# A change to a kernel

A Trainium2 kernel in raw Bass. Each change is traced through the code before it is run; then its result is given, and at the end why.

## The inputs

From the reference program:

~~~python
D_MODEL = 1024
BATCH = 1
SEQ = 512
DEPTH = 2
CHUNK = 64
Q_BLOCK = 128
RMS_EPS = 1e-6
ROPE_THETA = 500000.0
MLA_ROPE_THETA = 10000.0
MACARON_WEIGHT = 0.5
N_MOD = 9
D_FF = 2816
FOX_HEADS = 8
FOX_HD = 64
FOX_GATE_BIAS = 3.0
DSA_HEADS = 8
DSA_HD = 64
DSA_ROT = DSA_HD // 4
IDX_HEADS = 4
IDX_HD = 64
IDX_ROT = IDX_HD // 4
DSA_TOPK_MAX = 256
MLA_HEADS = 8
MLA_NOPE = 128
MLA_ROPE = 64
MLA_V = 128
MLA_Q_LORA = 384
MLA_KV_LORA = 256
MLA_DOWN = MLA_Q_LORA + MLA_KV_LORA + MLA_ROPE
HYB_SIZES = (FOX_HEADS * FOX_HD, FOX_HEADS * FOX_HD, FOX_HEADS * FOX_HD, FOX_HEADS,
             DSA_HEADS * DSA_HD, DSA_HEADS * DSA_HD, DSA_HEADS * DSA_HD,
             IDX_HEADS * IDX_HD, IDX_HEADS, IDX_HD)
HYB_IN = sum(HYB_SIZES)
HYB_OUT = FOX_HEADS * FOX_HD + DSA_HEADS * DSA_HD
N_EVEN = (DEPTH + 1) // 2
N_ODD = DEPTH // 2
D_FF_2 = 4 * D_MODEL
EPS = 1e-6
NEG_BIG = -1e30
M_HEADS = 4
M_DIM = D_MODEL // 16
M_WIDTH = M_HEADS * M_DIM
M_CONV = 4
M_CHUNK = 128
def setup_inputs(seed=0):
    out = dict(first_inputs(seed))
    for name, value in second_inputs(seed + 1).items():
        if name != "x":
            out[name + "_2"] = value
    return out
def setup_inputs(seed=0):
    import zlib
    import numpy as np
    out = dict(_drawn_inputs(seed))
    spreads = {}
    factors = {'norm_g': 5.083,
     'fox_b_f': 3.504,
     'mla_q_norm': 8.0,
     'mla_kv_norm': 8.0,
     'mlstm_norm_g_2': 8.0,
     'diff_q_norm_g_2': 7.515,
     'diff_k_norm_g_2': 7.57,
     'diff_subln_g_2': 4.37,
     'hgrn_lb_param_2': 3.283,
     'hgrn_norm_g_2': 8.0}
    for name, (base, spread) in spreads.items():
        noise = np.random.default_rng([zlib.crc32(name.encode()), seed]).standard_normal(out[name].shape)
        drawn = base * np.exp(spread * noise) if base else spread * noise
        out[name] = __import__('jax').numpy.asarray(drawn.astype(out[name].dtype))
    for name, factor in factors.items():
        out[name] = (out[name] * factor).astype(out[name].dtype)
    return out
~~~

## The kernel

This version passes the check below. Parts that the changes do not touch are left out, as marked.

~~~python
import math
from contextlib import ExitStack
import numpy as np
import concourse.bass as bass
from concourse import mybir
F32 = mybir.dt.float32
F32R = mybir.dt.float32r
I32 = mybir.dt.int32
U32 = mybir.dt.uint32
ALU = mybir.AluOpType
ACT = mybir.ActivationFunctionType
AX = mybir.AxisListType
P = 128
T = 512
NB = T // P
# ... lines 16 to 31 left out
DIFF_H = 4
RING = 4
# ... lines 34 to 75 left out
class Chain:
# ... lines 77 to 85 left out
    def __call__(self, ins):
        self.n += 1
        ins.then_inc(self.sem, 1)
        self.eng.wait_ge(self.sem, self.n if self.it is None else self.it * self.per + self.n)
class Place:
    def __init__(self, eng, sems):
        self.eng, self.sems = eng, sems
        self.slab = self.group = self.ada = 0
        self.cut = 0
        self.low = 0
        self.norm = self.sq = self.silu = self.tu = self.ur = 0
        self.rope = self.unit = self.prob = self.head = self.duo = self.slot = 0
# ... lines 98 to 100 left out
    def got(self, name, n=1):
        self.seen[name] = self.seen.get(name, 0) + n
        self.eng.wait_ge(self.sems(name), self.seen[name])
# ... lines 104 to 127 left out
XQ, XK, XO, AQ, AK, HQ, HF, HG, GI, GF, XV, AV, HV, SP = 0, 2, 4, 6, 10, 14, 16, 18, 20, 21, 22, 24, 28, 30
def build(nc, x, small, consts, consts2, pos, adab, w, out):
    with ExitStack() as ctx:
        sems = {}
        def s(name):
            if name not in sems:
                sems[name] = ctx.enter_context(nc.semaphore(name))
            return sems[name]
# ... lines 136 to 146 left out
        wk = sb("wk", [P, 6, T])
        tabs = sb("tabs", [P, 4, T])
        ring = sb("ring", [P, RING, SLAB])
        S = sb("S", [P, 2, T])
# ... lines 151 to 153 left out
        ada_acc = sb("ada_acc", [P, 256])
# ... lines 155 to 173 left out
        u_hi2 = over("u_hi2", [P, DC, T], "wk")
        kv_high = over("kv_high", [P, 2, T], "wk", 4)
        w_lo = over("w_lo", [P, RING, SLAB], "ring")
        w_hi = over("w_hi", [P, 2, SLAB], "S")
        big_r = over("big_r", [P, 32, T], "big")
        posi = big[:, 24, :].bitcast(I32)
        sqa = wk[:, 3, :]
# ... lines 181 to 187 left out
        LP = [ctx.enter_context(nc.psum_tensor(f"LP{i}", [P, 2, T], F32)) for i in range(2)]
        XBS = ctx.enter_context(nc.psum_tensor("XB", [P, 4, T], F32))
        XB = [XBS[:, i, :] for i in range(4)]
        LPF = [t[:, :, :].rearrange("p a b -> p (a b)") for t in LP]
        sel40 = nc.alloc_sbuf_tensor_at("sel40", [P, T], F32R, offset=place["ada_in"] + 4 * (NCONST2 + T))
        selw = cst2[:, NCONST2 + 2 * T:NCONST2 + 2 * T + 32]
        seld = cst2[:, NCONST2 + 2 * T + 32:NCONST2 + 2 * T + 78]
        def half_sums(i, rows):
            return seld[:, 6 - 2 * i:6 - 2 * i + rows]
        def full_sums(i, rows):
            return selw[:, 21 - i:21 - i + rows]
        def halves_of(i):
            return sel40[0:40, i * P:(i + 1) * P]
        def qk_rows(i, r=slice(0, 40)):
            return big[r, 26 + i, :]
        def qk_parts(i, r=slice(0, 40)):
# ... lines 204 to 210 stand in the diff
        def memory_step(n):
            return n % 2, n // 2
        def gate_row(i):
            return big[0:4, (GI, GF)[i], :] if i < 2 else tmp[0:4, (i - 2) // 2, T * (i % 2):T * (i % 2) + T]
        def gate_rest(i):
            return big[32 * i:32 * i + 4, 27 + i, :]
        RQ, RKV = tabs[:, 0, :], tabs[:, 1, :]
        def latent_root(i, b=0, n=NB):
            return st[:, 16 + 4 * i + b:16 + 4 * i + b + n]
        def latent_high(c):
            return big_r[:, KN + c, :] if c < CKV else kv_high[:, c - CKV, :]
# ... lines 222 to 224 left out
        OD = [tabs[:, 0:3, :].rearrange("p a b -> p (a b)").rearrange("p (j t) -> p j t", j=2),
              wk[:, 0:3, :].rearrange("p a b -> p (a b)").rearrange("p (j t) -> p j t", j=2)]
        def cc(name, a=0, n=None):
            t, (o, wd) = (cst, COFF[name]) if name in COFF else (cst2, COFF2[name])
            return t[:, o + a:o + (wd if n is None else a + n)]
# ... lines 230 to 240 left out
        def cum_tile(hh):
            return big[:, IQ + hh - 4, :] if hh >= 4 else (rt[:, :], rstd[:, :], tabs[:, 0, :], tabs[:, 1, :])[hh]
# ... lines 243 to 247 left out
        masks = wk[:, 4, 0:2 * P]
# ... lines 249 to 257 left out
        def ones_row(rows, n=T):
            return cc("ones", 0, 1)[rows, :].to_broadcast([rows.stop - rows.start, n])
        def sp_(name, a=0, n=1):
            return sm[:, SOFF[name][0] + a:SOFF[name][0] + a + n]
        def blk(b):
            return slice(b * P, (b + 1) * P)
        def half(i):
            return slice(64 * (i % 2), 64 * (i % 2) + 64)
# ... lines 266 to 270 left out
        xv, av, hv = vals(XV, 256), vals(AV, T), vals(HV, 256)
# ... lines 272 to 304 left out
        def w_high(q, width):
            if HIGH_HOME[q]:
                c = HIGH_HOME[q][0]
                return big_r[:, c:c + 4, :].rearrange("p a b -> p (a b)")[:, 0:width]
            return w_hi[:, q % 2, 0:width]
        def mixed_high(name, c):
            if name == "hybo":
                return big_r[:, FQ + c if c < 4 else DQ + c - 4, :]
            return big_r[:, QN + c if name == "mlao" else AV + c, :]
# ... lines 314 to 400 left out
        def _(pe):
            pl = Place(pe, s)
            def mm(o, lhsT, rhs, start=True, stop=True):
                return pe.matmul(o, lhsT=lhsT, rhs=rhs, start=start, stop=stop)
# ... lines 405 to 487 left out
            def fill_heads(n, times):
                if times and pl.head + n // NB > 1:
                    pe.wait_ge(s("o_taken"), pl.head + n // NB - 1)
# ... lines 491 to 545 left out
            def hidden_src(n, per=1):
                first, high, low = pl.low, big_r[:, 0:n, :], big_r[:, n:2 * n, :]
# ... lines 548 to 567 left out
            def diff_attention(l, score, val, beside):
                n_units = DIFF_H * NB
                u0, p0, h0 = 2 * l * n_units, pl.prob, pl.head
                for n in range(n_units + 3):
                    if n < n_units:
                        hh, qb = divmod(n, NB)
                        for m in range(2):
# ... lines 575 to 577 left out
                            score(hh, m, qb, XB[k % 3]).then_inc(s("diff_scores"), 1)
# ... lines 579 to 588 left out
                    if n >= 3:
                        i = n - 3
                        hh, qb = divmod(i, NB)
                        if qb == 0 and h0 + hh >= 2:
                            pe.wait_ge(s("o_taken"), h0 + hh - 1)
# ... lines 594 to 600 left out
            def attention(heads, score, val, hd):
# ... lines 602 to 605 left out
                for n in range(n_units + 3):
                    if n < n_units:
                        hh, qb = divmod(n, NB)
# ... lines 609 to 611 left out
                        score(hh, qb, XB[k % 2]).then_inc(s("scores_done"), 1)
# ... lines 613 to 621 left out
                    if n >= 3:
                        i = n - 3
                        hh, qb = divmod(i, NB)
                        k, g = p0 + i, h0 + hh // per
                        if i % (per * NB) == 0 and g >= 2:
                            pe.wait_ge(s("o_taken"), g - 1)
# ... lines 628 to 660 left out
            def index_products(first):
# ... lines 662 to 664 left out
                for n in range(first, first + 2):
# ... lines 666 to 668 left out
                    mm(idx_bank(n), big[half(i), IQ + i // 2, blk(qb)],
                       big[half(i), IK, 0:(qb + 1) * P]).then_inc(s("idx_done"), 1)
# ... lines 671 to 705 left out
            def duo_attention(pairs, scores, val, beside=None):
                n_steps = pairs * NB
                for n in range(n_steps + 3):
# ... lines 709 to 724 left out
                    if n >= 3:
                        k, (g, qb) = pl.duo + n - 3, divmod(n - 3, NB)
                        if qb == 0 and pl.head + g >= 2:
                            pe.wait_ge(s("o_taken"), pl.head + g - 1)
# ... lines 729 to 754 left out
            pe.wait_ge(s("o_taken"), pl.head)
# ... lines 756 to 810 left out
            pe.wait_ge(s("o_taken"), pl.head)
# ... lines 812 to 815 left out
            for l in range(DEPTH):
# ... lines 817 to 830 left out
                def qk_spread(i):
# ... lines 832 to 835 left out
                    mm(XB[0 if i in (5, 7) else 3][:, :], halves_of(i % 4), qk_parts(i // 4)).then_inc(s("qk_spread"), 1)
# ... lines 837 to 856 left out
                def amid_slab(k):
# ... lines 858 to 865 left out
                    if k == 7:
# ... lines 867 to 869 left out
                        for b in range(NB):
                            last = mm(XB[1][:, 4 * b:4 * b + 4], gate_row(3)[:, blk(b)], cc("ident")[0:4, 0:4])
# ... lines 872 to 884 left out
                def diff_score(hh, m, qb, bank):
                    return mm(bank[:, 0:(qb + 1) * P], big[half(m), AQ + hh, blk(qb)],
                              big[half(m), AK + hh, 0:(qb + 1) * P])
                def far_levels(n):
                    if n == 0:
                        pl.got("z_ready")
                        for cp in range(2):
                            for b in range(2):
                                for j in range(2):
                                    z = Z[half(j), cp, :]
# ... lines 895 to 897 left out
                    if n in (2, 4):
# ... lines 899 to 902 left out
                        for b in range(2):
                            for j in range(2):
                                z = Z[half(j), 2 + cp, :]
                                last = mm(LP[1][:, j, b * 256:b * 256 + 256], z[:, blk(b)], z[:, 256:T])
                        last.then_inc(s("far_mm"), 1)
                    if n == 6:
                        pe.wait_ge(s("far_taken"), 3 * l + 3)
                        for cp in range(2):
                            for b in range(NB):
                                v = [hv[:, b, 64 * (2 * cp + j):64 * (2 * cp + j) + 64] for j in range(2)]
                                for j in range(2):
                                    last = mm(LP[1][half(j), cp, blk(b)], v[j], AD[:, 2 * cp + j, blk(b)],
                                              start=b == 0, stop=b == NB - 1)
                                if b < NB - 1:
                                    o = (0, 384, 640)[b]
                                    for j in range(2):
                                        mm(LP[1][half(j), cp, (b + 1) * P:T], v[j],
# ... lines 920 to 922 left out
                def memory_scores(n):
                    cp, b = memory_step(n)
                    if n >= 2:
                        pe.wait_ge(s("ms_ready"), u0 + n - 1)
                    for j in range(2):
                        last = mm(LP[(n + 1) % 2][:, j, 0:T - b * P], big[half(j), XK + cp, blk(b)],
                                  big[half(j), XQ + cp, b * P:T])
                    last.then_inc(s("mqk_done"), 1)
                def spread_gate_rows(heads):
                    for i, hh in enumerate(heads):
                        last = mm(LP[1][:, i, :], cc("ident")[0:4, hh:hh + 1].to_broadcast([4, P]), gate_row(1))
                    last.then_inc(s("g_ready"), 1)
                def beside_maps(n):
# ... lines 936 to 942 left out
                    if n == 13:
                        pe.wait_ge(s("g_taken"), 2 * l + 2)
                        pl.got("em_rows")
                        for b in range(NB):
                            last = mm(LP[1][:, 0, 4 * b:4 * b + 4], gate_row(0)[:, blk(b)], cc("ident")[0:4, 0:4])
                        last.then_inc(s("em_cols"), 1)
                    if n == 16:
                        pe.wait_ge(s("em_taken"), l + 1)
                        pl.got("conv_silu", 4)
                        memory_scores(0)
# ... lines 953 to 956 left out
                diff_attention(l, diff_score, lambda hh, b: av[:, b, blk(hh)], beside_maps)
                def weighted(n):
                    cp, b = memory_step(n)
                    pe.wait_ge(s("ms_ready"), u0 + n + 1)
                    sn = (S, ET)[n % 2]
                    for j in range(2):
                        hh = 2 * cp + j
                        mm(XB[cp][half(j), b * P:T], xv[:, b, 64 * hh:64 * hh + 64], sn[:, j, 0:T - b * P],
                           start=b == 0, stop=b == NB - 1)
                    for j in range(2):
                        rows = slice(32 * (2 * cp + j), 32 * (2 * cp + j) + 32)
                        last = mm(XB[2][rows, b * P:T], cc("ones", 0, 32), sn[:, j, 0:T - b * P],
                                  start=b == 0, stop=b == NB - 1)
                    last.then_inc(s("m_out"), 1)
                def mix_sum(i, square):
                    for b in range(NB):
                        o = 8 * b + i
                        if i < DIFF_H:
                            last = mm(XB[3][:, o:o + 1], square[:, blk(b)], cc("ones", 0, 1))
# ... lines 976 to 1003 stand in the diff
                    if n >= 4:
                        mix_spread(n - 4)
                mix_spread(5)
                src = mixed(f"wo{l}")
                def out_products(k, chunks):
                    slab, group = pl.slab + k, pl.group + k
                    slot, p = slab % RING, group % 2
                    high, rest = w_high(pl.cut + k, DC * 256), w_lo[:, slot, :]
# ... lines 1012 to 1017 left out
                    for c in chunks:
                        u_high, u_rest = src(c)
                        for f in range(2):
                            o, cols = LP[p][:, f, :], slice(c * 256 + f * P, c * 256 + f * P + P)
# ... lines 1022 to 1026 left out
                out_products(0, range(2, 5))
                pl.got("den_copied")
                for b in range(NB):
                    last = pe.transpose(XB[2][:, blk(b)], E[:, 0, blk(b)], cc("ident"))
                last.then_inc(s("den_cols"), 1)
                out_products(0, range(5, DC))
                pl.got("num_squared")
                for b in range(NB):
                    for cp in range(2):
# ... lines 1036 to 1041 stand in the diff
                    for b in range(NB):
                        for j in range(2):
                            last = mm(XB[2 + cp][half(j), blk(b)], mem_col(cp, j, b).to_broadcast([P, 64]), cc("ident"))
                last.then_inc(s("num_spread"), 1)
                out_products(1, range(6, DC))
                out_products(0, range(2))
                out_products(1, range(2))
                for k in (2, 3):
                    out_products(k, (2, 3, 4, 5, 6, 7, 0, 1))
# ... lines 1051 to 1059 left out
        def _(act):
# ... lines 1061 to 1075 left out
            def high_mixed(name, c, n=1):
# ... lines 1077 to 1079 left out
                else:
                    f(big_r[:, AV + c:AV + c + n, :], u[:, c:c + n, :], ACT.Copy).then_inc(s("mix_high"), n)
# ... lines 1082 to 1109 left out
            def late_chunk(c, gains, twice):
                f(u_hi2[:, c, :], h[:, c, :], ACT.Copy, scale=gains[:, c:c + 1]).then_inc(s("u_high"), 1)
# ... lines 1112 to 1126 left out
            def late_rms(gains, per=1, cut_at=(7,), twice=False):
                act.wait_ge(s("total_ready"), pl.seen.get("total_ready", 0))
                for c in range(DC - 2 if twice else 0, DC):
# ... lines 1130 to 1133 left out
                    late_chunk(c, gains, twice)
# ... lines 1135 to 1346 left out
            for l in range(DEPTH):
# ... lines 1348 to 1352 left out
                def squares_of(k, it):
                    k += 1
                    if 1 <= k < 5:
# ... lines 1356 to 1359 left out
                        gains = sp_("qn", l) if k < 3 else key_gain(l)
# ... lines 1361 to 1418 left out
                def square_head(g, home):
                    act.wait_ge(s("o_taken"), o0 + g + 1)
                    f(home, u[:, 2 + g, :], ACT.Square).then_inc(s("mix_squared"), 1)
                def memory_exp(n):
# ... lines 1423 to 1426 left out
                    for j in range(2):
                        hh = 2 * cp + j
                        f(E[:, 2 * (n % 2) + j, 0:T - b * P], Z[:, hh, b * P:T], ACT.Exp,
                          bias=tokw[:, 4 * b + hh:4 * b + hh + 1]).then_inc(s("me_done"), 1)
                def beside_maps(n):
# ... lines 1432 to 1440 left out
                    if n == 16:
                        square_head(2, wk[:, 2, :])
                        act.wait_ge(s("probs_done"), pl.prob + DIFF_H * NB - 1)
# ... lines 1444 to 1449 left out
                for n in range(2, 2 * NB):
                    memory_exp(n)
                    high_quarter(pl.cut + (n - 1) // 4, (n - 1) % 4)
                    if n == 2:
                        pl.got("mix_summed")
                        f(mix_col(0), XB[3][:, 0:32], ACT.Sqrt, scale=1.0 / P, bias=cc("eps")).then_inc(s("mix_root"), 1)
                    if n >= 5:
                        act.wait_ge(s("mix_scaled"), 6 * l + n - 4)
                        high_mixed(f"wo{l}", n - 3)
                high_quarter(pl.cut + 1, 3)
                act.wait_ge(s("mix_scaled"), 6 * l + 4)
# ... lines 1461 to 1487 left out
        def _(gp):
            pl = Place(gp, s)
            def rest(q, it=0):
                slab, width = CUT_SLABS[q]
                gp.wait_ge(s("w_high"), at(normal_cuts(q), it, RING))
                gp.tensor_tensor(w_lo[:, slab % RING, 0:width], ring[:, slab % RING, 0:width],
                                 w_high(q, width).bitcast(F32), ALU.subtract).then_inc(s("w_cut"), 1)
# ... lines 1495 to 1656 left out
        def _(dve):
            pl = Place(dve, s)
            link = Chain(dve, s("vector_chain"))
            tt, ts, stt = dve.tensor_tensor, dve.tensor_scalar, dve.scalar_tensor_tensor
            def ada_acc_(a, it, amid=None, slot=0):
# ... lines 1662 to 1668 left out
                if 1 < a <= UP0:
                    dve.wait_ge(s("ada_acc"), sum(b < a for b in by_dve))
# ... lines 1671 to 1673 left out
                for c in range(1, DC):
# ... lines 1675 to 1678 left out
                    ins = stt(ada_acc[:, :] if c == DC - 1 and a < UP0 else part, wv[:, c * 256:(c + 1) * 256],
# ... lines 1680 to 1682 left out
                if a >= UP0:
# ... lines 1684 to 1686 left out
                    ins = dve.tensor_reduce(o, turned.rearrange("p (j t) -> p j t", t=32), AX.X, ALU.add)
                ins.then_inc(s(done), 1)
# ... lines 1689 to 1695 left out
            def take(name, body, before=None):
                n = WIDTH[name][0]
                n_ada = beside(pl, name)
                def one(k, it):
# ... lines 1700 to 1715 left out
            def dyn(t, k, it, step, n):
                a = step * k
                return slice(a, a + n) if isinstance(it, int) else bass.ds(it * step * RING + a, n)
            def root_total():
                dve.wait_ge(s("rt_ready"), pl.norm + 1)
                pl.norm += 1
                dve.reciprocal(root4(0, NB), rt4).then_inc(s("rstd_ready"), 1)
            def quarter_rest(q, i):
                slab, width = CUT_SLABS[q]
                pl.got("wo_high")
                ins = tt(quarter(w_lo[:, slab % RING, :], i), quarter(ring[:, slab % RING, :], i),
                         quarter(w_high(q, width), i).bitcast(F32), ALU.subtract)
                if i == 3:
                    ins.then_inc(s("wo_cut"), 1)
            def rest_mixed(name, c):
                pl.got("mix_high")
                tt(u_lo[:, c, :], u[:, c, :], mixed_high(name, c).bitcast(F32), ALU.subtract).then_inc(s("mix_cut"), 1)
# ... lines 1733 to 1746 left out
            def scale_in(dst, gains, high=None, shift=None, rooted=False):
# ... lines 1748 to 1752 left out
                for c in range(DC):
                    stt(dst[:, c, :], h[:, c, :], gains[:, c:c + 1], XB[0][:, :], ALU.mult, ALU.mult)\
                        .then_inc(s("u_scaled"), 1)
                for c in range(DC) if high is not None else ():
                    pl.got("u_high")
                    full, part = u[:, c, :], high[:, c, :].bitcast(F32)
                    if shift is None:
                        ins = tt(u_lo[:, c, :], full, part, ALU.subtract)
                    else:
                        ins = stt(u_lo[:, c, :], full, mod[:, shift + c:shift + c + 1], part, ALU.add, ALU.subtract)
                    ins.then_inc(s("u_ready"), 1)
                pl.tu += DC
            def late_input(gains, twice=False):
                norm_passed(DC - 3 if pl.wo else DC - 2)
                pl.wo = False
                for c in range(DC):
                    pl.got("u_high")
                    stt(u_lo[:, c, :], h[:, c, :], gains[:, c:c + 1], u_hi2[:, c, :].bitcast(F32), ALU.mult, ALU.subtract)\
# ... lines 1771 to 1773 left out
                if twice:
                    link(dve.reciprocal(first4, rt4))
                    link(tt(mean4, first4, first4, ALU.mult))
                    stt(mean4, XB[1][:, NB:2 * NB], 1.0 / D, mean4, ALU.mult, ALU.mult).then_inc(s("second_mean"), 1)
                    pl.got("second_root")
                    link(dve.reciprocal(mean4, mean4))
                    tt(root4(0, NB), mean4, first4, ALU.mult).then_inc(s("rstd_ready"), 1)
                else:
                    dve.reciprocal(root4(0, NB), rt4).then_inc(s("rstd_ready"), 1)
                pl.got("rstd_spread")
                link(dve.tensor_copy(R, XB[0][:, :]))
            def over_two(row, rows=P):
                return row.unsqueeze(1).to_broadcast([rows, 2, T])
# ... lines 1787 to 1798 left out
            def cut_hidden(k, it, p, first, per, product):
# ... lines 1800 to 1804 left out
                ts(big_r[:, dyn(big, k, it, per, per), :], o, 1.0, None, ALU.mult).then_inc(s("h_high"), 1)
            def hidden(k, it, p):
                dve.wait_ge(s("silu_done"), at(pl.silu + k + 1, it, RING))
                cut_hidden(k, it, p, pl.low, 1, lambda o:
                           tt(o, tmp[:, p, 0:T].unsqueeze(1), LP[p][:, 1:2, :], ALU.mult))
            def position_table(i):
# ... lines 1811 to 1819 left out
                for freq, quarter in ((("invf16", 0), ("invf16", 1), ("invf64", 0), ("invf64", 1))[i],):
# ... lines 1821 to 1823 left out
                    link(ts(x2, x2, MAGIC, None, ALU.add))
                    link(ts(x2, x2, MAGIC, None, ALU.subtract))
                    link(stt(x1, x2, -C1, x1, ALU.mult, ALU.add))
                    link(stt(x1, x2, -C2, x1, ALU.mult, ALU.add))
                    link(stt(x1, x2, -C3, x1, ALU.mult, ALU.add))
                    link(ts(x1, x1, math.pi / 2 * quarter, -3.1415925, ALU.add, ALU.max))
                    ts(o, x1, 3.1415925, None, ALU.min).then_inc(s("ang_ready"), 1)
                    dve.wait_ge(s("ang_ready"), i + 1)
            def second_block_constants():
# ... lines 1833 to 1838 stand in the diff
                link(dve.tensor_copy(selw[:, 21:22], cc("ones", 0, 1)))
                link(ts(seld, cc("blk64", 0, 46), 0.0, None, ALU.mult))
                for r in (0, 32):
                    link(dve.tensor_copy(seld[:, 6 + r:8 + r], selw[:, 6:8]))
                link(ts(sel40[0:40, :], cc("causal")[0:40, :], 0.0, None, ALU.mult))
                for r in (0, 32):
                    link(dve.tensor_copy(sel40[r:r + 8, :].rearrange("p (i t) -> p i t", t=64),
                                         cc("ident", r, 8)[r:r + 8, :].unsqueeze(2).to_broadcast([8, 8, 64])))
                link(ts(gate_w[:, :, 0:64], gate_flat, 1.0, None, ALU.mult))
                link(tt(gate_w[:, :, 64:128], gate_flat, gate_w[:, :, 0:64].bitcast(F32), ALU.subtract))
# ... lines 1849 to 1854 left out
                for l in range(DEPTH):
                    ins = tt(st[:, 18 + 2 * l:20 + 2 * l], lb[:, 2 * l:2 * l + 2], st[:, 16:18], ALU.subtract)
                ins.then_inc(s("second_raw"), 1)
                pl.got("second_exp")
                link(tt(st[:, 26:28], st[:, 22:24], st[:, 24:26], ALU.add))
                link(dve.reciprocal(st[:, 28:30], st[:, 26:28]))
                for l in range(DEPTH):
                    link(tt(st[:, 30 + 2 * l:32 + 2 * l], st[:, 22 + 2 * l:24 + 2 * l], st[:, 28:30], ALU.mult))
                link(tt(st[:, 34:36], st[:, 30:32], st[:, 30:32], ALU.subtract))
                link(tt(st[:, 36:38], st[:, 30:32], st[:, 32:34], ALU.add))
                link(tt(st[:, 36:38], st[:, 36:38], st[:, 30:32], ALU.subtract))
# ... lines 1866 to 1874 left out
                for l in range(DEPTH):
                    init = 0.8 - 0.6 * math.exp(-0.3 * l)
                    link(tt(st[:, 50 + l:51 + l], st[:, 47 + 2 * l:48 + 2 * l], st[:, 46 + 2 * l:47 + 2 * l], ALU.subtract))
                    link(ts(st[:, 50 + l:51 + l], st[:, 50 + l:51 + l], -init, None, ALU.add))
            def ffn(l, j, up, down):
                mod_in(l, j)
                if up == "gu00":
                    link(tt(quads[:, :], cc("ident", 0, 32), cc("ident", 32, 32), ALU.add))
                    link(tt(quads[:, :], quads[:, :], cc("ident", 64, 32), ALU.add))
                    link(tt(quads[:, :], quads[:, :], cc("ident", 96, 32), ALU.add))
                    ada_acc_(UP0, 0)
                    pl.slot = 1
                def add(k, it, p):
                    at_ = dyn(h, k, it, 1, 1)
                    o, g = h[:, at_, :], gate[:, at_]
                    stt(o, LP[p][:, 0:1, :], g, o, ALU.mult, ALU.add).then_inc(s(f"lin_taken{p}"), 1)
# ... lines 1891 to 1894 left out
                for part in "ab":
                    take(up + part, hidden)
                    pl.silu += FC // 2
                    pl.low += FC // 2
# ... lines 1899 to 1903 left out
            def residual(l, j, name):
                mod_gate(l, j, 1.0)
                def add(k, it, p):
                    for i in range(2):
                        c = 2 * k + i
                        ins = stt(h[:, c, :], LP[p][:, i, :], gate[:, c:c + 1], h[:, c, :], ALU.mult, ALU.add)
                    ins.then_inc(s(f"lin_taken{p}"), 1)
                take(name, add, lambda k: squares_before(k, False))
                pl.wo = True
            def plain(dst0):
                def body(k, it, p):
                    ts(big[:, bass.ds(it * 2 * RING + 2 * k + dst0, 2) if not isinstance(it, int)
                           else slice(dst0 + 2 * k, dst0 + 2 * k + 2), :], LP[p][:, :, :],
# ... lines 1917 to 1934 left out
            def diff_attention(l, dst, lam, beside):
                n_units = DIFF_H * NB
                u0, p0, h0 = 2 * l * n_units, pl.prob, pl.head
                def out_of(g):
                    dve.wait_ge(s("pv_done"), p0 + (g + 1) * NB)
                    dve.tensor_copy(u[:, dst + g, :], LP[0][:, (h0 + g) % 2, :]).then_inc(s("o_taken"), 1)
                for n in range(n_units + 3):
                    if n < n_units:
                        W = (n % NB + 1) * P
                        for m in range(2):
# ... lines 1945 to 1948 left out
                            dve.tensor_tensor_reduce(
                                out=S[:, m, 0:W], in0=XB[k % 3][:, 0:W], in1=cc("causal", T - W, W), scale=1.0,
# ... lines 1951 to 1967 left out
            def attention(heads, scale, hd, mask, dst, beside):
# ... lines 1969 to 1971 left out
                def out_of(g):
                    dve.wait_ge(s("pv_done"), p0 + (g + 1) * per * NB)
                    dve.tensor_copy(u[:, dst + g, :], LP[0][:, (h0 + g) % 2, :]).then_inc(s("o_taken"), 1)
# ... lines 1975 to 2000 left out
            def duo_attention(pairs, bias, dst, beside=None):
                n_steps = pairs * NB
                def out_of(g):
                    dve.wait_ge(s("pv_duo"), pl.duo + (g + 1) * NB)
                    dve.tensor_copy(u[:, dst + g, :], LP[0][:, (pl.head + g) % 2, :]).then_inc(s("o_taken"), 1)
# ... lines 2006 to 2047 left out
            def gates_high():
# ... lines 2049 to 2052 left out
                stt(hyb_row(2), hyb_row(0), -1.0, hyb_row(0), ALU.mult, ALU.max).then_inc(s("gate_abs"), 1)
# ... lines 2054 to 2058 left out
            def index_sums(first):
                for n in range(first, first + 2):
# ... lines 2061 to 2065 left out
                    stt(sc, idx_bank(n), iwc, before, ALU.mult, ALU.add).then_inc(s("idx_used"), 1)
# ... lines 2067 to 2123 left out
            def gate_tile(hh, qb, W):
                if qb == 0:
                    dve.wait_ge(s("cum_taken"), hh + 1)
# ... lines 2127 to 2145 left out
            def latents(k, it, p):
                pl.got("latent_squared")
                for i, (c, g) in enumerate((((0, sp_("q_norm", 0)), (1, sp_("q_norm", 1))),
                                            ((2, sp_("q_norm", 2)), (3, sp_("kv_norm", 0))),
                                            ((4, sp_("kv_norm", 1)), (KR, 1.0)))[k]):
                    ins = ts(big[:, c, :], LP[p][:, i, :], g, None, ALU.mult)
                ins.then_inc(s(f"lin_taken{p}"), 1)
            def latent_recip(i):
                pl.got("latent_root")
                dve.reciprocal(latent_root(i), latent_root(i)).then_inc(s("latent_recip"), 1)
# ... lines 2156 to 2159 left out
            def scaled(dst0, tile):
                def body(k, it, p):
                    tt(big[:, dst0 + 2 * k:dst0 + 2 * k + 2, :], LP[p][:, :, :],
                       tile.unsqueeze(1).to_broadcast([P, 2, T]), ALU.mult).then_inc(s(f"lin_taken{p}"), 1)
# ... lines 2164 to 2180 left out
            def values_taken(k, it, p):
                tt(mv[k], LPF[p].rearrange("p (t c) -> p t c", c=256),
                   latent_root(1).unsqueeze(2).to_broadcast([P, NB, 256]), ALU.mult).then_inc(s(f"lin_taken{p}"), 1)
# ... lines 2184 to 2198 left out
            for l in range(DEPTH):
# ... lines 2200 to 2210 left out
                def gates_begin():
                    link(ts(gate_row(3), gate_row(1), sp_("gateb", 2 * l + 1)[r4, :], None, ALU.add))
                    link(ts(gate_row(2), gate_row(3), 0.0, None, ALU.min))
                    stt(gate_row(4), gate_row(3), -1.0, gate_row(3), ALU.mult, ALU.max).then_inc(s("gate_abs"), 1)
# ... lines 2215 to 2237 left out
                def qk_recip(i):
                    pl.got("qk_summed")
                    r, low = slice(0, 40), slice(32, 40)
# ... lines 2241 to 2254 left out
                def recurrence_gates():
                    pl.got("h_sig")
                    for cp in range(2):
                        c = 2 * l + cp
                        lbc, olb = st[:, 34 + c:35 + c], st[:, 38 + c:39 + c]
                        ins = ts(big[:, HF + cp, :], big[:, HF + cp, :], olb, lbc, ALU.mult, ALU.add)
                    ins.then_inc(s("h_f"), 1)
                    for cp in range(2):
                        c = 2 * l + cp
                        ins = ts(big[:, SP + cp, :], big[:, SP + cp, :], st[:, 38 + c:39 + c], None, ALU.mult)
                    ins.then_inc(s("h_k"), 1)
# ... lines 2266 to 2270 left out
                def exponents(step):
# ... lines 2272 to 2276 left out
                    tt(X[:, :, 1, :], Bv[:, :, 1, :], ref, ALU.subtract).then_inc(s("x_ready"), 1)
                def take_level(step):
                    for cp in range(2):
# ... lines 2280 to 2283 left out
                        if step == 0:
                            ins = tt(ad, m, bk, ALU.mult)
                        else:
                            dve.wait_ge(s("level_taken"), k - 1)
                            ins = dve.copy_predicated(ad, m.bitcast(U32), bk)
                        ins.then_inc(s("level_taken"), 1)
                def conv(c):
# ... lines 2291 to 2295 left out
                    for d in (1, 2, 3):
                        ins = stt(y[:, d:T], xx[:, 0:T - d], tap[3 - d], y[:, d:T], ALU.mult, ALU.add)
                        if d < 3:
                            link(ins)
                    ins.then_inc(s("conv_raw"), 1)
                def in_taken(k, it, p):
# ... lines 2302 to 2305 left out
                    def scale_stream(chunks):
                        for i in chunks if l == 0 else ():
                            stt(h[:, i, :], h[:, i, :], sp_("final_g", i), XB[3][:, :], ALU.mult, ALU.mult)
# ... lines 2309 to 2344 left out
                per_token = root4(0, NB).unsqueeze(2).to_broadcast([P, NB, 256])
# ... lines 2346 to 2355 left out
                def far_taken(n):
                    if n == 1:
                        pl.got("far_mm")
                        for cp in range(2):
                            o = OD[cp].rearrange("p j (i t) -> p j i t", t=P)[:, :, 0:6:5, :]
                            i = LP[1][:, :, 256 * cp:256 * cp + 256].rearrange("p j (i t) -> p j i t", t=P)
                            ins = dve.tensor_copy(o, i)
                        ins.then_inc(s("far_taken"), 1)
# ... lines 2364 to 2372 left out
                def gate_diagonal(n):
# ... lines 2374 to 2377 left out
                    tt(g, g, cc("tri").unsqueeze(1).to_broadcast([P, 2, P]), ALU.add).then_inc(s("g_diag"), 1)
                def memory_weights(n):
# ... lines 2380 to 2384 left out
                    stt((S, ET)[n % 2][:, :, 0:W], LP[(n + 1) % 2][:, :, 0:W], 0.125, E[:, 2 * (n % 2):2 * (n % 2) + 2, 0:W],
# ... lines 2386 to 2391 left out
                    if n == 15:
                        pl.got("em_cols")
                        dve.tensor_copy(em_cols, LP[1][:, 0, 0:16]).then_inc(s("em_taken"), 1)
                    if n == 17:
                        memory_weights(0)
                diff_attention(l, 2, st[:, 50 + l:51 + l], beside_maps)
                link(ts(st[:, 52:53], sp_("subln", l), 1.0 - init, None, ALU.mult))
                pl.got("h_g")
                pl.got("o_sigmoid")
# ... lines 2401 to 2421 stand in the diff
                        rest_mixed(f"wo{l}", n - 4)
# ... lines 2423 to 2428 stand in the diff
                link(tt(mem_cols, mem_cols, den, ALU.max))
                link(stt(mem_cols, mem_cols, RMS_EPS, mem_cols, ALU.mult, ALU.mult))
                pl.got("num_summed")
                stt(mem_cols, XB[3][:, 0:16], 1.0 / P, mem_cols, ALU.mult, ALU.add).then_inc(s("num_rows"), 1)
                pl.got("num_squared")
                link(stt(u[:, 0:2, :], XBS[:, 0:2, :], sp_("mnorm", l), big[:, XO:XO + 2, :], ALU.mult, ALU.mult))
                pl.got("num_root")
                dve.reciprocal(mem_cols, mem_cols).then_inc(s("num_recip"), 1)
                pl.got("num_spread")
                tt(u[:, 0:2, :], u[:, 0:2, :], XBS[:, 2:4, :], ALU.mult).then_inc(s("mix_ready"), 1)
                pl.got("mix_high", 2)
                tt(u_lo[:, 0:2, :], u[:, 0:2, :], big_r[:, AV:AV + 2, :].bitcast(F32), ALU.subtract)\
# ... lines 2441 to 2447 left out
                def square(k, it, p):
                    if pl.low + k >= 2:
                        dve.wait_ge(s("h_cut"), at(pl.low + k - 1, it, RING))
                    o = tmp[:, p, :].rearrange("p (a b) -> p a b", a=2)
                    stt(o, LP[p][:, :, :], 0.0, over_two(R), ALU.max, ALU.mult).then_inc(s(f"lin_taken{p}"), 1)
                    dve.wait_ge(s("silu_done"), at(pl.silu + k + 1, it, RING))
                    ts(big_r[:, dyn(big, k, it, 2, 2), :], o, 1.0, None, ALU.mult).then_inc(s("h_high"), 1)
# ... lines 2455 to 2457 left out
                for part in "ab":
                    take(f"up{l}{part}", square)
                    pl.silu += 8
                    pl.low += 8
                    take(f"down{l}{part}", add1)
GROUPS = 4 * (FC + 2 * DC) + 18 + 3 + 6 + 4 + 4 + 4 + DEPTH * (10 + 4 + 4 + 16 + 2 * DC)
def _const_table(lam):
# ... lines 2465 to 2472 left out
    put("ident", np.eye(P))
    put("ones", np.ones((P, P)))
    put("blk64", (i[:, None] // 64 == i[None, :] // 64) * 1.0)
    for name, half in (("rot16", 8), ("rot64", 32)):
        r = np.zeros((P, P))
        for b in (0, 64):
            for k in range(half):
                r[b + half + k, b + k] = -1.0
                r[b + k, b + half + k] = 1.0
# ... lines 2482 to 2484 left out
    put("causal", m)
# ... lines 2486 to 2495 left out
    for name, rot, theta in (("invf16", 16, 500000.0), ("invf64", 64, 10000.0)):
        half = rot // 2
        f = np.exp(np.float32(-math.log(theta) * 2.0) * np.arange(half, dtype=np.float32) / np.float32(rot))
        col = np.zeros((64, 1), np.float32)
        col[:half, 0] = f
        col[half:rot, 0] = f
        put(name, np.concatenate([col, col]))
    put("eps", np.full((P, 1), RMS_EPS))
    half = 8
    inv = np.float32(500000.0) ** (-np.arange(half, dtype=np.float32) / half)
    ang = t.astype(np.float32)[None, :] * inv[:, None].astype(np.float32)
    cos, sin = np.ones((64, T)), np.zeros((64, T))
    for k in (0, half):
        cos[k:k + half] = np.cos(ang.astype(np.float64))
        sin[k:k + half] = np.sin(ang.astype(np.float64))
# ... lines 2511 to 2513 left out
    for cp in range(2):
        for half in range(2):
            sel[2 * cp + half, cp * P + 64 * half:cp * P + 64 * half + 64] = 1.0
# ... lines 2517 to 2603 left out
    got = r.results[0]["out"]
    return np.ascontiguousarray(got.transpose(1, 0, 2).reshape(D, T).T)[None]
~~~

## The check

Each version is built for the chip and then run in the instruction-level simulator with its race detector on. The run must end, and the outputs must be finite and agree with the reference within bounds. A version can fail by a data race, a semaphore race, a deadlock, NaN or inf, wrong values, a read of memory that it has not written, or a refusal by the build. The simulator fills memory that was never written with NaN and refuses most reads of bytes that still belong to an earlier tile.

## Change 1, to the kernel above

~~~diff
--- before.py
+++ after.py
@@ -204,7 +204,11 @@
             return big_r[r, 29 - i, :]
         def mix_col(i, b=None, n=1):
             return ada_acc[:, 0:32] if b is None else ada_acc[:, 8 * b + i:8 * b + i + n]
+        mix_factors = ada_acc[:, 64:224].rearrange("p (b j) -> p b j", j=40)
+        mix_parts = big_r[0:40, HV, :]
         em_cols, mem_cols = ada_acc[:, 32:48], ada_acc[:, 48:64]
+        def mix_bank(i):
+            return LP[0][:, 0, :] if i == 5 else XB[3][:, :]
         def mem_col(cp, j, b):
             o = 4 * b + 2 * cp + j
             return mem_cols[:, o:o + 1]
@@ -976,28 +980,34 @@
                         else:
                             last = mm(XB[3][:, o:o + 2], square[:, blk(b)], selw[:, 6:8])
                     return last
+                def mix_turn():
+                    pl.got("mix_recip")
+                    for b in range(NB):
+                        last = mm(XB[3][0:40, blk(b)], mix_factors[:, b, :], cc("ident"))
+                    last.then_inc(s("mix_spread"), 1)
                 def mix_spread(i):
                     if i == 0:
                         pl.got("mix_recip")
-                    else:
+                    elif i < 5:
                         pe.wait_ge(s("mix_scaled"), 6 * l + i)
-                    for b in range(NB):
-                        if i < DIFF_H:
-                            last = mm(XB[3][:, blk(b)], mix_col(i, b).to_broadcast([P, P]), cc("ident"))
-                        for j in range(2) if i >= DIFF_H else ():
-                            last = mm(XB[3][half(j), blk(b)], mix_col(2 * i - 4 + j, b).to_broadcast([P, 64]), cc("ident"))
-                    last.then_inc(s("mix_spread"), 1)
+                    one = sel40[0:40, 64 * i:64 * i + 1].to_broadcast([40, P]) if i < DIFF_H else halves_of(i - 2)
+                    mm(mix_bank(i), one, mix_parts).then_inc(s("mix_spread"), 1)
+                weighted(0)
+                pe.wait_ge(s("o_taken"), pl.head)
+                memory_scores(1)
                 pl.got("mix_squared", 4)
                 for cp in range(2):
                     mix_sum(4 + 2 * cp, tabs[:, cp, :])
-                for hh in range(3):
+                mix_sum(0, wk[:, 0, :])
+                memory_scores(2)
+                for hh in (1, 2):
                     mix_sum(hh, wk[:, hh, :])
-                pe.wait_ge(s("o_taken"), pl.head)
-                memory_scores(1)
-                weighted(0)
+                weighted(1)
                 pl.got("mix_squared")
                 mix_sum(3, tabs[:, 2, :]).then_inc(s("mix_summed"), 1)
-                for n in range(2, 2 * NB + 1):
+                for n in range(3, 2 * NB + 1):
+                    if n == 4:
+                        mix_turn()
                     if n < 2 * NB:
                         memory_scores(n)
                     weighted(n - 1)
@@ -1036,6 +1046,7 @@
                         o = 4 * b + 2 * cp
                         last = mm(XB[3][:, o:o + 2], Z[:, cp, blk(b)], selw[:, 6:8])
                 last.then_inc(s("num_summed"), 1)
+                pe.wait_ge(s("mix_scaled"), 6 * (l + 1))
                 out_products(1, range(2, 6))
                 pl.got("num_recip")
                 for cp in range(2):
@@ -1833,6 +1844,7 @@
                 dve.wait_ge(s("const2_in"), 16 * (1 + 2 * DEPTH))
                 tt(gain[:, :], sp_("final_g", 0, DC), sp_("norm1", 0, DC), ALU.mult).then_inc(s("gain_ready"), 1)
                 link(ts(cc("causal"), cc("causal"), -1.0, None, ALU.mult))
+                link(ts(ada_acc[:, 64:224], cc("causal", 0, 160), 0.0, None, ALU.mult))
                 link(ts(selw, cc("blk64", 0, 32), 0.0, None, ALU.mult))
                 link(ts(selw[:, 6:7], cc("blk64", 0, 1), 2.0, None, ALU.mult))
                 link(ts(selw[:, 7:8], cc("blk64", 64, 1), 2.0, None, ALU.mult))
@@ -2401,21 +2413,31 @@
                 def mix_scale(i):
                     pl.got("mix_spread")
                     gains = st[:, 52:53] if i < DIFF_H else sp_("hnorm", l)
-                    stt(u[:, 2 + i, :], u[:, 2 + i, :], gains, XB[3][:, :], ALU.mult, ALU.mult)\
+                    stt(u[:, 2 + i, :], u[:, 2 + i, :], gains, mix_bank(i), ALU.mult, ALU.mult)\
                         .then_inc(s("mix_scaled"), 1)
                     if i >= DIFF_H:
                         dve.wait_ge(s("mix_scaled"), 6 * l + i + 1)
                         cp = i - DIFF_H
                         tt(u[:, 6 + cp, :], u[:, 6 + cp, :], big[:, HG + cp, :], ALU.mult).then_inc(s("h_gated"), 1)
                 for n in range(1, 2 * NB + 1):
+                    if n == 4:
+                        low = slice(32, 40)
+                        pl.got("mix_spread")
+                        link(ts(mix_parts, XB[3][0:40, :], 1.0, None, ALU.mult))
+                        tt(mix_parts[low, :], XB[3][low, :], mix_parts[low, :].bitcast(F32), ALU.subtract)\
+                            .then_inc(s("mix_recip"), 1)
                     if n < 2 * NB - 1:
                         gate_diagonal(n + 1)
                     if n < 2 * NB:
                         memory_weights(n)
-                    quarter_rest(pl.cut + (n - 1) // 4, (n - 1) % 4)
+                    if n <= 4:
+                        quarter_rest(pl.cut, n - 1)
                     if n == 3:
                         pl.got("mix_root")
-                        dve.reciprocal(mix_col(0), mix_col(0)).then_inc(s("mix_recip"), 1)
+                        roots = mix_col(0).rearrange("p (b i) -> p b i", i=8)
+                        for o in (0, 32):
+                            ins = dve.reciprocal(mix_factors[:, :, o:o + 8], roots)
+                        ins.then_inc(s("mix_recip"), 1)
                     if n >= 4:
                         mix_scale(n - 4)
                     if n >= 6:
@@ -2423,6 +2445,8 @@
                 mix_scale(5)
                 for c in (5, 6, 7):
                     rest_mixed(f"wo{l}", c)
+                for i in range(4):
+                    quarter_rest(pl.cut + 1, i)
                 dve.wait_ge(s("den_cols"), l + 1)
                 den = XB[2][:, 0:T:32]
                 link(stt(mem_cols, den, -1.0, em_cols, ALU.mult, ALU.max))
~~~

### Trace

1. The diff, hunk by hunk.
   - Helpers: `mix_factors` is columns 64:224 of `ada_acc` as [128, 4, 40]. `mix_parts` is `big_r[0:40, HV, :]`. `mix_bank(i)` is LP[0] half 0 for i = 5, else XB[3].
   - PE: new `mix_turn` (four matmuls into XB[3] rows 0:40). `mix_spread` now multiplies a selector from `sel40` by `mix_parts`. `weighted(0)`, `memory_scores(1)`, `memory_scores(2)` and `weighted(1)` move among the `mix_sum` calls, and the loop starts at n = 3.
   - PE: a wait on `mix_scaled` 6(l+1) before `out_products(1, range(2, 6))`.
   - Vector constants: columns 64:224 of `ada_acc` are zeroed.
   - Vector: `mix_scale` reads `mix_bank(i)`. At n = 4 it writes `mix_parts` and increments `mix_recip`. The reciprocal writes two groups of `mix_factors`. The second slab's `quarter_rest` calls move after the loop.

2. Shapes and first writes of `mix_factors`. The view has 160 columns, four blocks of 40. The reciprocals fill offsets 0:8 and 32:40 of each block. Offsets 8:32 come from `link(ts(ada_acc[:, 64:224], cc("causal", 0, 160), 0.0, None, ALU.mult))`. `mix_col(0)` is columns 0:32, and `em_cols` and `mem_cols` are 32:64, so nothing overlaps. Are all 32 root inputs written? `mix_sum` for 0 to 3 fills offset i, and calls 4 and 6 fill two columns each, so all eight offsets per block are written. This closes.

3. Arithmetic. `mm(XB[3][0:40, blk(b)], mix_factors[:, b, :], cc("ident"))` gives factors transposed, [40, 128]. Rows 0:8 hold the factors, rows 32:40 hold them again, and 8:32 are zero. The vector engine then writes the rounded value to rows 0:40 and the residual to 32:40. `sel40` has ones in rows r and 32 + r over columns 64r to 64r + 63. For i = 2, column 128 picks row 2. For i = 4, `halves_of(2)` is columns 256:384, rows 4 and 5 for the two halves. Values are right if `mix_parts` survives.

4. XB[3] order. ACT reads `XB[3][:, 0:32]` for the root; DVE waits `mix_root`, then increments `mix_recip`; PE's `mix_turn` waits `mix_recip`. DVE reads XB[3] only after `pl.got("mix_spread")`, and its second `mix_recip` gates `mix_spread(0)`. Spread i, for i from 1 to 4, waits `mix_scaled` 6l + i, so the bank has been read. The counts match: seven `mix_spread` per layer against one plus six `got` calls, and two `mix_recip` against two. This closes.

5. Does the reordering block? `weighted(0)` needs `ms_ready` u0 + 1, given by `memory_weights(0)` at n = 17 of `beside_maps`. `memory_scores(2)` needs the same value. `weighted(1)` needs u0 + 2, from DVE's trip n = 1, which needs `memory_scores(1)`, already issued, and ACT's exponent. DVE's n = 3 needs `mix_root`, hence `mix_summed`, which PE reaches after `weighted(1)`. No cycle appears in the printed lines.

6. LP[0] for spread 5. `memory_scores(7)` wrote LP[(7 + 1) % 2] = LP[0]. PE's `weighted(7)` waits `ms_ready` u0 + 8, after DVE has read it. Against the following `out_products(0, range(2, 5))`, the bank depends on the parity of `pl.group`, and lines 1012–1017 are left out, so nothing is settled there. The added wait protects the k = 1 group.

7. Who else owns the bytes of `mix_parts`? The constants line gives AV = 24, HV = 28, SP = 30, so `mix_parts` is chunk 28, rows 0:40. The old tenant, `hv`, is read by PE in the far levels, issued during `diff_attention`. DVE's write comes after the mix products of later PE work (`mix_turn`), so those matmuls are earlier on PE, which starts and completes matmuls in order. That side closes.

8. The next tenant. `mixed_high` returns `big_r[:, QN + c if name == "mlao" else AV + c, :]` for names other than "hybo", so for `wo{l}` chunk c sits at 24 + c. Chunk 4 is therefore 24 + 4 = 28, exactly HV. The ACT writer agrees: `f(big_r[:, AV + c:AV + c + n, :], u[:, c:c + n, :], ACT.Copy)`. Does that write come before the last read of `mix_parts`?

9. ACT's loop is `for n in range(2, 2 * NB)`, n = 2 to 7. At n ≥ 5 it waits `mix_scaled` 6l + n − 4 and calls `high_mixed(f"wo{l}", n - 3)`.
   - n = 5: wait 6l + 1, chunk 2, big chunk 26.
   - n = 6: wait 6l + 2, chunk 3, big chunk 27.
   - n = 7: wait 6l + 3, chunk 4, big chunk 28, all 128 partitions.
   
   The diff leaves these lines alone.

10. PE's reads of chunk 28. `mix_spread(3)` is at n = 7 and waits `mix_scaled` 6l + 3, the same value ACT waits for. `mix_spread(4)` at n = 8 waits 6l + 4, and `mix_spread(5)` has no n but follows the loop; by the `elif i < 5` it has no `mix_scaled` wait. All three read `mix_parts`.

11. Could another edge hold ACT back until spread 5 is done? DVE's `mix_scale(2)` at its n = 6 brings the count to 6l + 3 (three scales, i = 0, 1, 2). ACT's only printed wait after that is satisfied. Its `memory_exp(7)` stands before the copy and feeds `memory_weights(7)`, so it cannot wait on a later spread without blocking DVE's n = 7, where `mix_scale(3)` follows. No increment by PE after spread 3 is waited for before the copy. Does PE instead wait for the copy? The `mix_high` consumer is DVE's `rest_mixed(…, n - 4)`, which takes chunk 4 at n = 8, after `mix_scale(4)`, so spreads 3 and 4 are not behind it. Write and reads are unordered both ways.

12. In the old text the spreads took `mix_col(i, b)` from `ada_acc`, so chunk 28 was free at that point. Engines are independent processors, as the Trainium skill's big-picture page says, and unsynchronised access to the same memory is a real hazard. Here ACT writes rows 0:40 of chunk 28 while PE may read them in spread 3, and likely before spread 4, so that the selectors would then multiply u's chunk 4 values.

13. Remaining places. The moved `quarter_rest` calls take `wo_high` in order, and `wo_cut` for the first slab is still given at i = 3, n = 4. The residual `tt` has one PSUM and one SBUF input at rows 32:40, a legal start. The zeroing of `ada_acc` comes in the second block's setup, after `const2_in`, whose table sits in the `ada_in` place.

14. Weighing. The chunk 28 overlap rests on printed indices and waits on both sides, in each layer, with no ordering edge. The race detector should report ACT's copy against PE's `mix_spread` reads before any output is compared. Wrong values are the secondary consequence, and the LP[0] parity is only a possibility. The forecast is a data race on `big_r[0:40, 28, :]`.

Verdict before the run: it fails with a data race (chance of passing: 4 in 100).

### Result

The version failed with a data race.

~~~text
RaceCondition: Single-core race (core 0)
READ(big_r_83) without proper synchronization with prior op WRITE(big_r_83) which is Activation instruction #780, but this READ is only synchronized with Activation instructions through #774.
Prior Instruction I-17067 : ACT Activation wait:S[mix_scaled]>=3 out=[dt.float32r@big_r_83_set+14336:[[16384, 128], [1, 512]]] in=[dt.float32@u_50_set+2048:[[4096, 128], [1, 512]], 0, 1, 0] func=ActivationFunctionType.Copy  update:S[mix_high]++1
Current Instruction I-10873 :  PE Matmult wait:S[mix_scaled]>=3 out=[dt.float32@XB_set+1536:[[2048, 128], [1, 512]]] in=[dt.float32r@big_r_83_set+14336:[[16384, 40], [1, 512]], dt.float32r@sel40_85_set+192:[[512, 40], [0, 128]]] start_tensor_calc=True stop_tensor_calc=True tile_size=(64, 128) tile_position=(0, 0)  update:S[mix_spread]++1
~~~

## Trying a fix

Steps 8 to 11 found it: Activation #780 is the copy of chunk 4 into byte 14336, chunk 28, and the PE read is spread 3 of `mix_parts`; both wait `mix_scaled` 3. The copy must follow spread 5, so ACT needs the seventh `mix_spread` of the layer.

~~~diff
--- before.py
+++ after.py
@@ -1467,4 +1467,6 @@
                     if n >= 5:
                         act.wait_ge(s("mix_scaled"), 6 * l + n - 4)
+                        if n == 7:
+                            act.wait_ge(s("mix_spread"), 7 * (l + 1))
                         high_mixed(f"wo{l}", n - 3)
                 high_quarter(pl.cut + 1, 3)
~~~

The count 7(l + 1) is the turn plus six spreads, so every PE read of `mix_parts` precedes the copy. Spread 5 needs `mix_scaled` 6l + 4 and `weighted(7)`, whose exponent ACT has already issued; DVE gives both before it asks for chunk 4, so no cycle is visible. The next layer's increments come after the counted ones. The left-out ownership of LP[0] could still hide a second race, but the added PE wait suggests it was provided for. Chance of passing: 82 in 100.

The patched version passed the check.

The run confirms that seven `mix_spread` counts per layer order the copy without deadlock; the patched version was not run on a chip. The patch cures the fault. It gives up the overlap of ACT's chunk 4 copy with spreads 4 and 5. The cause calls 14336 a byte, but the message's `[1, 512]` counts elements: 28 × 512. The try's remark that the added PE wait provides for LP[0] rests on left-out lines.

## Why change 1 failed

The deciding rule, from the Trainium skill's architecture page, is that engines run in parallel and synchronize only through semaphores; the message shows this write and this read without such synchronization. That two engines are released by one value does not by itself order one before the other. ACT's copy was harmless in the passing kernel because its spreads read `ada_acc`. A chip could be harmed: the selectors could multiply u's values instead of factors (not run).

The trace in hindsight. Steps 8 to 11 decided it, and they hold. Step 6 left open whether spread 5 in LP[0] meets `out_products(0, range(2, 5))`, because the lines with the bank waits are left out; the patched version keeps those lines and no race was reported there, which settles that doubt for the simulator only. Step 11 relied on ACT's printed waits; the message supports that.

To carry over. When operands move into a reused buffer, list every later tenant of those bytes by index on every engine, and check that the last new read is ordered before that tenant's write; a wait for the same semaphore value on two engines does not by itself order one before the other.
